# A change to a kernel

A Trainium2 kernel in Tile. Each change is traced through the code before it is run; then its result is given, and at the end why.

## The inputs

From the reference program:

~~~python
D_MODEL = 1024
BATCH = 1
SEQ = 512
DEPTH = 2
DEC_BATCH = 1
DEC_SEQ = 512
PAST_LEN = 128
GRID_W = 64
ROPE_THETA = 10000.0
EPS = 1e-6
NEG = -1e30
Q_BLOCK = 128
HEAD_DIM = 64
N_BRANCH = 4
BRANCH_W = 256
A_HEADS = 4
A_NOPE = 64
A_ROPE = 32
A_V = 64
A_Q_LORA = 256
A_KV_LORA = 128
A_IN = A_Q_LORA + A_KV_LORA + A_ROPE
B_HEADS = 4
B_KV = 2
B_IN = (B_HEADS + 2 * B_KV) * HEAD_DIM
C_HEADS = 4
C_KV = 2
C_WINDOW = 128
C_BLOCK = 128
C_IN = (C_HEADS + 2 * C_KV) * HEAD_DIM
D_HEADS = 4
D_KV = 2
D_GROUPS = ((128, 1), (512, 4), (2048, 16))
D_BLOCK = 64
D_GROUP_IN = (D_HEADS + 2 * D_KV) * HEAD_DIM
D_IN = len(D_GROUPS) * D_GROUP_IN
GATE_IN = N_BRANCH * BRANCH_W
MERGE_IN = N_BRANCH * D_MODEL
N_IN = A_IN + B_IN + C_IN + D_IN + GATE_IN + MERGE_IN
kernel_name = "hybrid_gated_parallel_encoder"
_drawn_inputs = setup_inputs
def setup_inputs(seed: int = 0) -> dict:
    key = jax.random.key(seed)
    ks = jax.random.split(key, 16)
    f = jnp.float32
    def gain(k, shape):
        return jnp.ones(shape, f) + 0.02 * jax.random.normal(k, shape, f)
    return {
        'x_prompt': jax.random.normal(ks[0], (BATCH, SEQ, D_MODEL), f),
        'x_sample': jax.random.normal(ks[1], (DEC_BATCH, DEC_SEQ, D_MODEL), f),
        'norm_in': gain(ks[2], (DEPTH, D_MODEL)),
        'w_in': jax.random.normal(ks[3], (DEPTH, D_MODEL, N_IN), f) * D_MODEL ** -0.5,
        'a_q_norm': gain(ks[4], (DEPTH, A_Q_LORA)),
        'w_q_up': jax.random.normal(ks[5], (DEPTH, A_Q_LORA, A_HEADS * (A_NOPE + A_ROPE)), f) * A_Q_LORA ** -0.5,
        'a_kv_norm': gain(ks[6], (DEPTH, A_KV_LORA)),
        'w_kv_up': jax.random.normal(ks[7], (DEPTH, A_KV_LORA, A_HEADS * (A_NOPE + A_V)), f) * A_KV_LORA ** -0.5,
        'b_q_norm': gain(ks[8], (DEPTH, HEAD_DIM)),
        'b_k_norm': gain(ks[9], (DEPTH, HEAD_DIM)),
        'c_sink': 0.5 * jax.random.normal(ks[10], (DEPTH, C_HEADS), f),
        'w_branch': jax.random.normal(ks[11], (DEPTH, N_BRANCH, BRANCH_W, D_MODEL), f) * BRANCH_W ** -0.5,
        'w_out': jax.random.normal(ks[12], (DEPTH, D_MODEL, D_MODEL), f) * D_MODEL ** -0.5,
        'final_norm': gain(ks[13], (D_MODEL,)),
    }
def setup_inputs(seed=0):
    import zlib
    import numpy as np
    out = dict(_drawn_inputs(seed))
    spreads = {}
    factors = {'norm_in': 8.0,
     'a_q_norm': 8.0,
     'a_kv_norm': 8.0,
     'b_q_norm': 8.0,
     'b_k_norm': 8.0,
     'c_sink': 8.0,
     'final_norm': 2.744}
    for name, (base, spread) in spreads.items():
        noise = np.random.default_rng([zlib.crc32(name.encode()), seed]).standard_normal(out[name].shape)
        drawn = base * np.exp(spread * noise) if base else spread * noise
        out[name] = __import__('jax').numpy.asarray(drawn.astype(out[name].dtype))
    for name, factor in factors.items():
        out[name] = (out[name] * factor).astype(out[name].dtype)
    return out
~~~

## The kernel

This version passes the check below. Parts that the changes do not touch are left out, as marked.

~~~python
import numpy as np
import concourse.bass as bass
import concourse.tile as tile
from concourse import bass_isa, mybir
from concourse._compat import with_exitstack
F32 = mybir.dt.float32
F32R = mybir.dt.float32r
AF = mybir.ActivationFunctionType
ALU = mybir.AluOpType
RED = bass_isa.ReduceOp
P = 128
T = 512
DM = 1024
NK = DM // P
DEPTH = 2
EPS = 1e-6
NEG = -1e30
SC_A = 96.0**-0.5
SC = 64.0**-0.5
T_D, T_A, T_B, T_C, T_Z, N_T = 0, 12, 15, 19, 23, 31
@with_exitstack
def trunk(ctx, tc, x0, x1, wp, wr, wu, wg, wb, wm, wo, vec, rope, msk, eye, y0, y1):
    nc = tc.nc
    sb = ctx.enter_context(tc.tile_pool(name="sb", bufs=1))
    pp = ctx.enter_context(tc.tile_pool(name="pp", bufs=1, space=bass.MemoryType.PSUM))
    dr = ctx.enter_context(tc.tile_pool(name="dr", bufs=1, space=bass.MemoryType.DRAM))
    mm, act = nc.tensor.matmul, nc.scalar.activation
    tt, stt = nc.vector.tensor_tensor, nc.vector.scalar_tensor_tensor
    ptt = nc.gpsimd.tensor_tensor
    uid = [0]
    share = [0, 0]
    def new(tag, shape, dt=F32, bufs=1):
        uid[0] += 1
        return sb.tile(shape, dt, tag=tag, name=f"{tag}_{uid[0]}", bufs=bufs)
    def bank(tag, bufs):
        uid[0] += 1
        return pp.tile([P, T], F32, tag=tag, name=f"{tag}_{uid[0]}", bufs=bufs)
    def pmm():
        return bank("mm", 4)
    def pss():
        return bank("ss", 2)
    def pso():
        return bank("so", 1)
    def pmi():
        return bank("mi", 1)
    def f(ap):
        return ap.bitcast(F32)
    ident = new("ident", [P, P])
    vecs = new("vecs", [P, vec.shape[1]])
    def vcol(l, j):
        c = l * 24 + j
        return vecs[:, c : c + 1]
    phalf = vecs[:, 59:60]
    ones = new("ones", [P, P])
    nc.vector.memset(ones, 1.0)
    heads = new("heads", [P, P])
    nc.vector.memset(heads, 0.0)
    for h in range(2):
        nc.vector.memset(heads[64 * h : 64 * h + 64, 64 * h : 64 * h + 64], 1.0)
    tabs = {}
    def load_tabs(names=None):
        for n, name in enumerate(("cos", "sin", "bcos", "bsin", "atab")):
            if name not in tabs and (names is None or name in names):
                tabs[name] = new(name, [P, T])
                nc.sync.dma_start(out=tabs[name], in_=rope[n])
        if names is not None:
            return
        nc.sync.dma_start(out=ident, in_=eye)
        tabs["band"] = new("band", [P, 384])
        nc.sync.dma_start(out=tabs["band"], in_=msk[:, 0:384])
        tabs["tri"] = new("tri", [P, 384])
        nc.sync.dma_start(out=tabs["tri"], in_=msk[:, 384:768])
        tabs["blk"] = new("blk", [P, P])
        nc.sync.dma_start(out=tabs["blk"], in_=msk[:, 768:896])
    def piece(src, n, into=None):
        raw = new("wr", [P, 640], F32, 3)
        nc.sync.dma_start(out=raw[:, :n], in_=src)
        if into is None:
            hi = new("wh", [P, 640], F32R, 4)
            lo = new("wl", [P, 640], F32R, 4)
        else:
            hi, lo = into[:, 0, :], into[:, 1, :]
        nc.scalar.copy(out=hi[:, :n], in_=raw[:, :n])
        share[1] += share[0]
        engine = tt if share[1] >= 6 else ptt
        share[1] %= 6
        engine(out=lo[:, :n], in0=raw[:, :n], in1=f(hi[:, :n]), op=ALU.subtract)
        return hi, lo
    def mm3(ps, wh, wl, xh, xl, first, last):
        mm(ps, wh, xh, start=first, stop=False)
        mm(ps, wh, xl, start=False, stop=False)
        mm(ps, wl, xh, start=False, stop=last)
    def project(ps, src, xn, extra=None, pieces=None, t=slice(0, T)):
        for h in range(2):
            wh, wl = pieces[h] if pieces else piece(src[h], src[h].shape[-1])
            for k in range(4):
                s = slice(k * P, (k + 1) * P)
                x = xn[4 * h + k]
                mm3(ps, wh[:, s], wl[:, s], x[:, 0, t], x[:, 1, t], h + k == 0, h * k == 3)
            if extra is not None:
                pb, yy = extra
                s = slice(4 * P, 5 * P)
                mm3(pb, wh[:, s], wl[:, s], yy[h][:, 0, :], yy[h][:, 1, :], h == 0, h == 1)
    def split(hi, lo, src):
        nc.scalar.copy(out=hi, in_=src)
        tt(out=lo, in0=src, in1=f(hi), op=ALU.subtract)
    def rstd(tiles, blocks, dim, tag="rs", pool=False, n=T):
        g = n // 32
        if pool:
            s = tiles[0]
            for t in tiles[1:]:
                tt(out=s, in0=s, in1=t, op=ALU.add)
            a = new("rs", [P, T], F32, 3)
            nc.gpsimd.partition_all_reduce(a[:, :n], s[:, :n], P, RED.add)
            inv = 1.0 / dim
        else:
            ps = pmi()
            for i, sq in enumerate(tiles):
                mm(ps[:, :n], blocks, sq[:, :n], start=i == 0, stop=i == len(tiles) - 1)
            a = new("rs", [P, T], F32, 3)
            act(out=a[:, :n], in_=ps[:, :n], func=AF.Copy, scale=1.0 / dim)
            inv = 1.0
        b = new("rs", [P, T], F32, 3)
        nc.vector.transpose(out=b[:, :n], in_=a[:, :n])
        ms = new("ms", [P, 16], F32, 2)
        nc.vector.tensor_scalar(out=ms[:, :g], in0=b[:, :n].rearrange("p (g j) -> p g j", j=32)[:, :, 0], scalar1=inv, scalar2=EPS, op0=ALU.mult, op1=ALU.add)
        rs = new("rstd", [P, 16], F32, 4)
        ptt(out=rs[:, :g], in0=ms[:, :g], in1=phalf.to_broadcast([P, g]), op=ALU.pow)
        a = new("rs", [P, T], F32, 3)
        nc.vector.tensor_copy(
            out=a[:, :n].rearrange("p (g j) -> p g j", j=32),
            in_=rs[:, :g].rearrange("p (g o) -> p g o", o=1).to_broadcast([P, g, 32]),
        )
        b = new(tag, [P, T], F32, {"rs": 3, "lr": 2}[tag])
        nc.vector.transpose(out=b[:, :n], in_=a[:, :n])
        return b
    def squares(acc, x, k, n=T, apart=False):
        if k == 0:
            acc = new("rx", [P, T], F32, 2)
            nc.scalar.square(out=acc[:, :n], in_=x)
            return acc
        sq = new("rs", [P, T], F32, 3)
        nc.scalar.square(out=sq[:, :n], in_=x)
        if apart:
            return [acc, sq]
        tt(out=acc[:, :n], in0=acc[:, :n], in1=sq[:, :n], op=ALU.add)
        return acc
    def rotary(ps, rows, cos, sin, g=None, gs=None):
        a, b = rows
        x = new("rx", [P, T], F32, 2)
        xs = new("rs", [P, T], F32, 3)
        if g is None:
            tt(out=x[a:b], in0=ps[a:b], in1=cos[a:b], op=ALU.mult)
# ... lines 154 to 162 left out
        tt(out=x[a:b], in0=x[a:b], in1=xs[a:b], op=ALU.add)
        return x
    def perm(ap, dil):
        if dil == 1:
            return ap
        return ap.rearrange("p (c i) -> p i c", c=dil)
    def nat(ap, dil):
        if dil == 1:
            return ap
        return ap.rearrange("p (i c) -> p i c", c=dil)
    def nat_c(ap, dil):
        return ap.rearrange("p (i c) -> p c i", c=dil)
    def pack_q(x, dil=1):
        q = new("qk", [P, 2, T], F32R, 8)
        for h in range(2):
            a = 64 * h
            o = 64 - a
            nc.scalar.copy(out=perm(q[a : a + 64, h, :], dil), in_=nat(x[a : a + 64], dil))
            tt(out=perm(q[o : o + 64, h, :], dil), in0=nat(x[a : a + 64], dil), in1=f(perm(q[a : a + 64, h, :], dil)), op=ALU.subtract)
        return q
    def pack_k(x, a, dil=1):
        k = new("qk", [P, 2, T], F32R, 8)
        own = 0 if a == 0 else 1
        src = nat(x[a : a + 64], dil)
        hi = perm(k[a : a + 64, own, :], dil)
        nc.scalar.copy(out=hi, in_=src)
        o = 64 - a
        nc.scalar.copy(out=perm(k[o : o + 64, 1 - own, :], dil), in_=src)
        tt(out=perm(k[o : o + 64, own, :], dil), in0=src, in1=f(hi), op=ALU.subtract)
        tt(out=perm(k[a : a + 64, 1 - own, :], dil), in0=src, in1=f(hi), op=ALU.subtract)
        return k
    def pack_v(ps):
        v = new("v", [P, 4, P], F32R, 4)
        split(v[:, :, 0:64], v[:, :, 64:128], ps)
        return v
    def flip(src, rows):
        ps = pmi()
        a, b = rows
        n = b - a
        for j in range(4):
            nc.tensor.transpose(ps[:, j * n : (j + 1) * n], src[a:b, j * P : (j + 1) * P], ident[a:b, a:b])
        return ps[:, : 4 * n].rearrange("p (j d) -> p j d", j=4)
    def head_norm(ps, x):
        sq = new("rs", [P, T], F32, 3)
        nc.scalar.square(out=sq, in_=ps)
        tt(out=x, in0=x, in1=rstd([sq], heads, 64), op=ALU.mult)
    def halves(w):
        n = w.shape[-1]
        hi = new("ph", [P, T], F32R, 6)
        lo = new("ph", [P, T], F32R, 6)
        split(hi[:, :n], lo[:, :n], w)
        return hi[:, :n], lo[:, :n]
    def top(t):
        m = new("mr", [P, T], F32, 4)
        nc.gpsimd.partition_all_reduce(m, t, P, RED.max)
        return m
    def total(t):
        s = new("mr", [P, T], F32, 4)
        nc.gpsimd.partition_all_reduce(s, t, P, RED.add)
        return s
    def finish(y, rows, o):
        a, b = rows
        u = new("u", [P, T], F32, 2)
        nc.scalar.copy(out=u[a:b], in_=o[64:128])
        tt(out=y[a:b], in0=o[0:64], in1=u[a:b], op=ALU.add)
    def gate(y, r0, r1, z, l):
        nc.scalar.copy(out=r0[64:128], in_=r1[64:128])
        nc.vector.reciprocal(out=r0, in_=r0)
        stt(out=r0, in0=z, scalar=0.5, in1=r0, op0=ALU.mult, op1=ALU.mult)
        tt(out=y, in0=y, in1=r0, op=ALU.mult)
        out = new("y", [P, 2, T], F32R, 3)
        split(out[:, 0, :], out[:, 1, :], y)
        return out
    def silu(ps):
        t = new("th", [P, T], F32, 2)
        act(out=t, in_=ps, func=AF.Tanh, scale=0.5)
        z = new("z", [P, T], F32, 2)
        stt(out=z, in0=t, scalar=1.0, in1=ps, op0=ALU.add, op1=ALU.mult)
        return z
    def dense_head(scores, v, scale):
        s = new("s", [P, 4 * T], F32, 2)
        for j in range(4):
            ps = pss()
            scores(ps, j)
            act(out=s[:, j * T : (j + 1) * T], in_=ps, func=AF.Copy, scale=scale)
        t = new("mr", [P, T], F32, 4)
        tt(out=t, in0=s[:, 0:T], in1=s[:, T : 2 * T], op=ALU.max)
        for j in (2, 3):
            tt(out=t, in0=t, in1=s[:, j * T : (j + 1) * T], op=ALU.max)
        m = top(t)
        for c in range(2):
            w = s[:, c * 2 * T : (c + 1) * 2 * T]
            w3 = w.rearrange("p (j q) -> p j q", j=2)
            tt(out=w3, in0=w3, in1=m.rearrange("p (o q) -> p o q", o=1).to_broadcast([P, 2, T]), op=ALU.subtract)
            act(out=w, in_=w, func=AF.Exp)
        o = pso()
        for j in range(4):
            w = s[:, j * T : (j + 1) * T]
            ph, pl = halves(w)
            mm(o, v[:, j, :], ph, start=j == 0, stop=False)
            mm(o, v[:, j, :], pl, start=False, stop=j == 3)
        t = new("mr", [P, T], F32, 4)
        ptt(out=t, in0=s[:, 0:T], in1=s[:, T : 2 * T], op=ALU.add)
        for j in (2, 3):
            ptt(out=t, in0=t, in1=s[:, j * T : (j + 1) * T], op=ALU.add)
        return o, total(t)
    def pair_scores(ps, k, ks, q):
        mm(ps, k[:, 0, ks], q, start=True, stop=False)
        mm(ps, k[:, 1, ks], q, start=False, stop=True)
    def dense_pair(q, k, v, z, l):
        y = new("yf", [P, T], F32, 1)
        rr = []
        for h in range(2):
            def scores(ps, j, h=h):
                pair_scores(ps, k, slice(j * P, (j + 1) * P), q[:, h, :])
            o, rs = dense_head(scores, v, SC)
            finish(y, (64 * h, 64 * h + 64), o)
            rr.append(rs)
        return gate(y, rr[0], rr[1], z, l)
    C_OFF = (0, 256, 640, 1024, 1280)
    C_Q = ((0, 256), (0, 384), (128, 512), (256, 512))
    C_M = ((128, 384), (0, 384), (0, 384), (0, 256))
    def window_pair(q, k, v, z, l, sink):
        ss = [new("s", [P, 4 * T], F32, 2) for _ in range(2)]
        for j in range(4):
            a, b = C_Q[j]
            ks = slice(j * P, (j + 1) * P)
            ma, mb = C_M[j]
            if b - a == 256:
                ps = pss()
                pair_scores(ps.rearrange("p (h q) -> p h q", h=2), k, ks, q[:, :, a:b])
                got = [ps[:, 0:256], ps[:, 256:512]]
            else:
                got = []
                for h in range(2):
                    ps = pss()
                    pair_scores(ps[:, : b - a], k, ks, q[:, h, a:b])
                    got.append(ps[:, : b - a])
            for h in range(2):
                stt(out=ss[h][:, C_OFF[j] : C_OFF[j + 1]], in0=got[h], scalar=SC, in1=tabs["tri"][:, ma:mb], op0=ALU.mult, op1=ALU.add)
        y = new("yf", [P, T], F32, 1)
        rr = []
        for h in range(2):
            s = ss[h]
            def fold(eng, op):
                t = new("mr", [P, T], F32, 4)
                eng(out=t[:, 0:256], in0=s[:, 0:256], in1=s[:, 256:512], op=op)
                eng(out=t[:, 256:512], in0=s[:, 1024:1280], in1=s[:, 768:1024], op=op)
                eng(out=t[:, 256:384], in0=t[:, 256:384], in1=s[:, 512:640], op=op)
                eng(out=t[:, 128:256], in0=t[:, 128:256], in1=s[:, 640:768], op=op)
                return t
            m = top(fold(tt, ALU.max))
            nc.vector.tensor_scalar(out=m, in0=m, scalar1=sink[h], scalar2=None, op0=ALU.max)
            for j in range(4):
                a, b = C_Q[j]
                w = s[:, C_OFF[j] : C_OFF[j + 1]]
                tt(out=w, in0=w, in1=m[:, a:b], op=ALU.subtract)
            for c in (0, 640):
                act(out=s[:, c : c + 640], in_=s[:, c : c + 640], func=AF.Exp)
            act(out=m, in_=m, func=AF.Exp, scale=-1.0, bias=sink[h])
            o = pso()
            for n, j in enumerate((1, 2, 0, 3)):
                a, b = C_Q[j]
                w = s[:, C_OFF[j] : C_OFF[j + 1]]
                ph, pl = halves(w)
                mm(o[:, a:b], v[:, j, :], ph, start=n == 0, stop=False, skip_group_check=True)
                mm(o[:, a:b], v[:, j, :], pl, start=False, stop=n == 3, skip_group_check=True)
            finish(y, (64 * h, 64 * h + 64), o)
            rs = total(fold(tt, ALU.add))
            tt(out=rs, in0=rs, in1=m, op=ALU.add)
            rr.append(rs)
        return gate(y, rr[0], rr[1], z, l)
    D_Q = ((0, 256), (256, 512), (64, 320), (192, 448))
    D_K = (0, 3, 1, 2)
    def dilated_pair(qs, ks_, vs, z, l):
        ss = [new("s", [P, 4 * T], F32, 2) for _ in range(2)]
        band, blk = tabs["band"], tabs["blk"]
        moff = (128, 0, 64, 64)
        for n in range(4):
            a, b = D_Q[n]
            j = D_K[n]
            ps = pss()
            pair_scores(ps.rearrange("p (h q) -> p h q", h=2), ks_[0], slice(j * P, (j + 1) * P), qs[0][:, :, a:b])
            for h in range(2):
                stt(out=ss[h][:, n * 256 : n * 256 + 256], in0=ps[:, h * 256 : h * 256 + 256], scalar=SC, in1=band[:, moff[n] : moff[n] + 256], op0=ALU.mult, op1=ALU.add)
        for gi in (1, 2):
            mask = (band[:, 128:256] if gi == 1 else blk).rearrange("p (o q) -> p o q", o=1).to_broadcast([P, 2, P])
            for half in range(2):
                ps = pss()
                for c in range(2):
                    sl = slice((half * 2 + c) * P, (half * 2 + c + 1) * P)
                    pair_scores(ps[:, c * 256 : c * 256 + 256].rearrange("p (h q) -> p h q", h=2), ks_[gi], sl, qs[gi][:, :, sl])
                p4 = ps.rearrange("p (c h q) -> p c h q", c=2, h=2)
                base = 512 + gi * 512 + half * 256
                for h in range(2):
                    stt(out=ss[h][:, base : base + 256].rearrange("p (c q) -> p c q", c=2), in0=p4[:, :, h, :], scalar=SC, in1=mask, op0=ALU.mult, op1=ALU.add)
        rr, tots = [], []
        for h in range(2):
            s = ss[h]
            s4, s16 = s[:, 1024:1536], s[:, 1536:2048]
            def fold(eng, op):
                t = new("mr", [P, T], F32, 4)
                eng(out=nat(t, 4), in0=nat(s[:, 0:512], 4), in1=perm(s4, 4), op=op)
                eng(out=nat(t, 16), in0=nat(t, 16), in1=perm(s16, 16), op=op)
                eng(out=t[:, 64:320], in0=t[:, 64:320], in1=s[:, 512:768], op=op)
                eng(out=t[:, 192:448], in0=t[:, 192:448], in1=s[:, 768:1024], op=op)
                return t
            m = top(fold(tt, ALU.max))
            tt(out=s[:, 0:512], in0=s[:, 0:512], in1=m, op=ALU.subtract)
            tt(out=s[:, 512:768], in0=s[:, 512:768], in1=m[:, 64:320], op=ALU.subtract)
            tt(out=s[:, 768:1024], in0=s[:, 768:1024], in1=m[:, 192:448], op=ALU.subtract)
            act(out=s[:, 0:1024], in_=s[:, 0:1024], func=AF.Exp)
            for gi, dil in ((1, 4), (2, 16)):
                w = s[:, 512 + gi * 512 : 1024 + gi * 512]
                w3 = w.rearrange("p (c i) -> p c i", c=dil)
                tt(out=w3, in0=w3, in1=nat_c(m, dil), op=ALU.subtract)
            act(out=s[:, 1024:2048], in_=s[:, 1024:2048], func=AF.Exp)
            tots.append(fold(ptt, ALU.add))
        acc = []
        for h in range(2):
            s = ss[h]
            o = pso()
            for n, jj in enumerate((0, 1, 2, 3)):
                a, b = D_Q[jj]
                if jj % 2 == 0:
                    ph, pl = halves(s[:, jj * 256 : jj * 256 + 512])
                pc = (jj % 2) * 256
                mm(o[:, a:b], vs[0][:, D_K[jj], :], ph[:, pc : pc + 256], start=n == 0, stop=False, skip_group_check=True)
                mm(o[:, a:b], vs[0][:, D_K[jj], :], pl[:, pc : pc + 256], start=False, stop=n == 3, skip_group_check=True)
            ac = new("u", [P, T], F32, 2)
            nc.scalar.copy(out=ac, in_=o)
            acc.append(ac)
        for gi, dil in ((1, 4), (2, 16)):
            for half in range(2):
# ... lines 397 to 401 left out
                for h in range(2):
                    w = ss[h][:, base : base + 256].rearrange("p (c q) -> p c q", c=2)
                    nc.scalar.copy(out=ph4[:, :, h, :], in_=w)
                    tt(out=pl4[:, :, h, :], in0=w, in1=f(ph4[:, :, h, :]), op=ALU.subtract)
                o = pso()
                for c in range(2):
                    sl = slice(c * 256, c * 256 + 256)
                    mm(o[:, sl], vs[gi][:, half * 2 + c, :], ph[:, sl], start=True, stop=False)
                    mm(o[:, sl], vs[gi][:, half * 2 + c, :], pl[:, sl], start=False, stop=True)
                for h in range(2):
                    if gi == 1:
                        ov = o.rearrange("p (c h q) -> p c h q", c=2, h=2)[:, :, h, :]
                        av = nat_c(acc[h], 4)[:, half * 2 : half * 2 + 2, :]
                        tt(out=av, in0=ov, in1=av, op=ALU.add)
                    else:
                        for c in range(2):
                            ov = o[:, c * 256 + h * 128 : c * 256 + h * 128 + 128].rearrange("p (c i) -> p c i", c=4)
                            b0 = (half * 2 + c) * 4
                            av = nat_c(acc[h], 16)[:, b0 : b0 + 4, :]
                            tt(out=av, in0=ov, in1=av, op=ALU.add)
        y = new("yf", [P, T], F32, 1)
        for h in range(2):
            d = 64 * h
            nc.scalar.copy(out=y[d : d + 64], in_=acc[h][64:128] if h == 0 else acc[h][0:64])
            tt(out=y[d : d + 64], in0=y[d : d + 64], in1=acc[h][d : d + 64], op=ALU.add)
            rr.append(total(tots[h]))
        return gate(y, rr[0], rr[1], z, l)
    saved = [None, None]
    def load(l, q_, xin, yout):
        src = xin if l == 0 else saved[q_]
        xt = []
        for h in range(2):
            xl = new("s", [P, 4 * T], F32, 2)
            nc.scalar.dma_start(out=xl.rearrange("p (k t) -> p k t", k=4), in_=src[:, 4 * h : 4 * h + 4, :])
            xt += [xl[:, k * T : (k + 1) * T] for k in range(4)]
        return xt
    def normalise(l, xt, bc, both):
        xn = []
        for k in range(NK):
            t = xt[k]
            stt(out=t, in0=t, scalar=vcol(l, k), in1=bc, op0=ALU.mult, op1=ALU.mult)
            x = new(f"xn{k}", [P, 2, T], F32R)
            nc.scalar.copy(out=x[:, 0, :], in_=t)
            (ptt if both and k % 2 else tt)(out=x[:, 1, :], in0=t, in1=f(x[:, 0, :]), op=ALU.subtract)
            xn.append(x)
        return xn
    def prepare(l, *args):
        xt = load(l, *args)
        acc = None
        for k in range(NK):
            acc = squares(acc, xt[k], k)
        return normalise(l, xt, rstd([acc], ones, DM, pool=True), False)
    def begin(xin):
        nc.scalar.dma_start(out=vecs, in_=vec)
        warm = new("ms", [P, 16], F32, 2)
        act(out=warm, in_=ones[:, 0:16], func=AF.Exp)
        src = wp[0, T_D + 6 * 1]
        early = [new("s", [P, 4 * T], F32, 2) for _ in range(2)]
        xt = [early[k // 4][:, (k % 4) * T : (k % 4 + 1) * T] for k in range(NK)]
        xg, pieces, acc = [], [], None
        for k in range(NK):
            nc.sync.dma_start(out=xt[k], in_=xin[:, k, :])
            if k % 4 == 0:
                pieces.append(piece(src[k // 4], 512))
            x = new("qk", [P, 2, T], F32R, 8)
            act(out=x[:, 0, :], in_=xt[k], func=AF.Copy, scale=vcol(0, k))
            stt(out=x[:, 1, :], in0=xt[k], scalar=vcol(0, k), in1=f(x[:, 0, :]), op0=ALU.mult, op1=ALU.subtract)
            xg.append(x)
            acc = squares(acc, xt[k], k)
        load_tabs(("cos", "sin"))
        bc = rstd([acc], ones, DM, "lr")
        ct, st = new("u", [P, T], F32, 2), new("u", [P, T], F32, 2)
        xn = normalise(0, xt, bc, True)
        ptt(out=ct, in0=tabs["cos"], in1=bc, op=ALU.mult)
        ptt(out=st, in0=tabs["sin"], in1=bc, op=ALU.mult)
        return xn, (xg, pieces, ct, st, bc)
    def layer(l, q_, xin, last_out, xn, ahead, early=None):
        def ptile(n, x=xn, pieces=None):
            ps = pmm()
            project(ps, wp[l, n], x, pieces=pieces)
            return ps
        def zpair(i, g):
            return silu(ptile(T_Z + 2 * i + g))
# ... lines 485 to 517 left out
        def proj_pairs(base, ct, st, norms=None):
            out_q = []
            for g in range(2):
# ... lines 521 to 523 left out
                else:
                    x = rotary(ps, (0, P), ct, st, norms[0], norms[1])
                    head_norm(ps, x)
                out_q.append(pack_q(x))
            ps = ptile(base + 2)
            if norms is None:
                x = rotary(ps, (0, P), ct, st)
            else:
                x = rotary(ps, (0, P), ct, st, norms[2], norms[3])
                head_norm(ps, x)
            ks = [pack_k(x, 0), pack_k(x, 64)]
            ps = ptile(base + 3)
            vt = new("rs", [P, T], F32, 3)
            nc.scalar.copy(out=vt, in_=ps)
            vp = flip(vt, (0, P))
            vs = [pack_v(vp[:, :, 64 * g : 64 * g + 64]) for g in range(2)]
            return out_q, ks, vs
        def latents():
            lat, sqs = [], []
            for j in range(3):
                ps = ptile(T_A + j)
                t = new("qk", [P, 2, T], F32R, 8)
                g = vcol(l, 8 + j)
                act(out=t[:, 0, :], in_=ps, func=AF.Copy, scale=g)
                stt(out=t[:, 1, :], in0=ps, scalar=g, in1=f(t[:, 0, :]), op0=ALU.mult, op1=ALU.subtract)
                sq = new("rs", [P, T], F32, 3)
                nc.scalar.square(out=sq, in_=ps)
                lat.append(t)
                sqs.append(sq)
                if j == 1:
                    rq = rstd(sqs, ones, 256, "lr", pool=True)
            rkv = rstd(sqs[2:], ones, 128, "lr", pool=True)
            raw = new("wr", [P, 640], F32, 3)
            nc.sync.dma_start(out=raw[:, :512], in_=wr[l])
            pair = [new("wh", [P, 640], F32R, 4) for _ in range(2)]
            for c in range(2):
                w = pair[c][:, :512].rearrange("p (k n c) -> p k n c", k=4, n=2)
                r = raw[:, 256 * c : 256 * c + 256].rearrange("p (k c) -> p k c", k=4)
                nc.scalar.copy(out=w[:, :, 0, :], in_=r)
                ptt(out=w[:, :, 1, :], in0=r, in1=f(w[:, :, 0, :]), op=ALU.subtract)
            ps = pmm()
            for k in range(NK):
                for c in range(2):
                    mm(ps, pair[k // 4][:, (k % 4) * P : (k % 4) * P + P], xn[k][:, c, :], start=k + c == 0, stop=k * c == NK - 1)
            x = new("rx", [P, T], F32, 2)
            xs = new("rs", [P, T], F32, 3)
            nc.scalar.copy(out=xs[0:64], in_=ps[64:128])
            tt(out=xs[0:64], in0=xs[0:64], in1=ps[0:64], op=ALU.add)
            tt(out=x[64:96], in0=xs[0:32], in1=tabs["atab"][0:32], op=ALU.mult)
            tt(out=xs[64:96], in0=xs[32:64], in1=tabs["atab"][32:64], op=ALU.mult)
            tt(out=x[64:96], in0=x[64:96], in1=xs[64:96], op=ALU.add)
            kr = new("qk", [P, 2, T], F32R, 8)
            split(kr[64:96, 0, :], kr[64:96, 1, :], x[64:96])
            return lat, kr, rq, rkv
        def up(h, lat, kr, rq, rkv):
            wh, wl = piece(wu[l, h], 384)
            ps = pmm()
            for k in range(2):
                s = slice(k * P, (k + 1) * P)
                mm3(ps, wh[:, s], wl[:, s], lat[k][:, 0, :], lat[k][:, 1, :], k == 0, k == 1)
            x = new("rx", [P, T], F32, 2)
            xs = new("rs", [P, T], F32, 3)
            tt(out=x, in0=ps, in1=rq, op=ALU.mult)
            tt(out=xs[64:96], in0=x[96:128], in1=tabs["atab"][96:128], op=ALU.mult)
            tt(out=x[64:96], in0=x[64:96], in1=tabs["atab"][64:96], op=ALU.mult)
            tt(out=x[64:96], in0=x[64:96], in1=xs[64:96], op=ALU.add)
            q = new("qk", [P, 2, T], F32R, 8)
            split(q[0:96, 0, :], q[0:96, 1, :], x[0:96])
            ps = pmm()
            mm3(ps, wh[:, 256:384], wl[:, 256:384], lat[2][:, 0, :], lat[2][:, 1, :], True, True)
            x = new("rx", [P, T], F32, 2)
            tt(out=x, in0=ps, in1=rkv, op=ALU.mult)
            k = new("qk", [P, 2, T], F32R, 8)
            split(k[0:64, 0, :], k[0:64, 1, :], x[0:64])
            nc.scalar.copy(out=k[64:96, :, :], in_=f(kr[64:96, :, :]))
            v = pack_v(flip(x, (64, 128)))
            return q, k, v
        def latent_pair(g, lat, z):
            y = new("yf", [P, T], F32, 1)
            rr = []
            for h in range(2):
                q, k, v = up(2 * g + h, *lat)
                def scores(ps, j, q=q, k=k):
                    s = slice(j * P, (j + 1) * P)
                    mm3(ps, k[0:96, 0, s], k[0:96, 1, s], q[0:96, 0, :], q[0:96, 1, :], True, True)
                o, rs = dense_head(scores, v, SC_A)
                finish(y, (64 * h, 64 * h + 64), o)
                rr.append(rs)
            return gate(y, rr[0], rr[1], z, l)
        def merge(i, yy, a=0, b=NK):
            for m in range(a, b):
                ps, pb = pmm(), pmm()
                project(ps, wm[l, i, m], xn, (pb, yy))
                th = new("th", [P, T], F32, 2)
                act(out=th, in_=ps, func=AF.Tanh, scale=0.5)
                stt(out=th, in0=th, scalar=1.0, in1=pb, op0=ALU.add, op1=ALU.mult)
                tt(out=merged[m], in0=merged[m], in1=th, op=ALU.add)
        def G(a, b):
            for m in range(a, b):
                ps = pmm()
                project(ps, wg[l, m], xn)
                merged[m] = new(f"mg{m}", [P, T], F32)
                act(out=merged[m], in_=ps, func=AF.Tanh, scale=0.5)
        def BR(a, b):
            yy = [st["D", 0], st["D", 1]]
            for m in range(a, b, 2):
                wh, wl = piece(wb[l, m // 2], 512)
                for c in range(2):
                    pb = pmm()
                    for k in range(2):
                        s = slice((2 * c + k) * P, (2 * c + k + 1) * P)
                        mm3(pb, wh[:, s], wl[:, s], yy[k][:, 0, :], yy[k][:, 1, :], k == 0, k == 1)
                    x = merged[m + c]
                    stt(out=x, in0=x, scalar=1.0, in1=pb, op0=ALU.add, op1=ALU.mult)
        st = {}
        def D(g):
            d = proj_d(g)
            st["D", g] = dilated_pair(*d, zpair(3, g), l)
        def LAT():
            st["lat"] = latents()
        def A(g):
            st["A", g] = latent_pair(g, st["lat"], zpair(0, g))
        def PB():
            st["b"] = proj_pairs(T_B, tabs["bcos"], tabs["bsin"], [vcol(l, j) for j in (11, 12, 13, 14)])
        def B(g):
            q, k, v = st["b"]
            st["B", g] = dense_pair(q[g], k[g], v[g], zpair(1, g), l)
        def PC():
            st["c"] = proj_pairs(T_C, tabs["cos"], tabs["sin"])
        def C(g):
            q, k, v = st["c"]
            st["C", g] = window_pair(q[g], k[g], v[g], zpair(2, g), l, [vcol(l, 16 + 2 * g), vcol(l, 17 + 2 * g)])
        def M(n, a, b):
            merge("ABC".index(n), [st[n, 0], st[n, 1]], a, b)
# ... lines 658 to 694 left out
        if l < DEPTH - 1:
            saved[q_] = dr.tile([P, NK, T], F32, tag=f"x{q_}", name=f"x{q_}")
        last = l == DEPTH - 1
        n = T // 2 if last and q_ == 1 else T
        res = [new(f"mg{m}", [P, T], F32) for m in range(NK)]
        kept = {}
        for c in range(0, T, n):
            t = slice(c, c + n)
            acc = None
            for i, m in enumerate(range(NK) if c == 0 else (6, 7, 2, 3, 4, 5, 0, 1)):
                old = new("u", [P, T], F32, 2)
                nc.scalar.dma_start(out=old[:, :n], in_=old_x[:, m, t])
                ps = pmm()
                share[0] = 0 if n == T else (6, 0)[c > 0]
                if n < T and m not in kept:
                    kept[m] = []
                    for h in range(2):
                        into = new(f"xn{(2 * m + h) % 8}", [P, 2, T], F32R) if c == 0 and 2 <= m < 6 else None
                        kept[m].append(piece(wo[l, m, h], 512, into))
                project(ps[:, :n], wo[l, m], ms, pieces=kept.get(m), t=t)
                if m < 2:
                    kept.pop(m, None)
                x = res[m][:, t]
                tt(out=x, in0=ps[:, :n], in1=old[:, :n], op=ALU.add)
                if last:
                    acc = squares(acc, x, i, n, apart=c > 0 and i == NK - 1)
                    act(out=x, in_=x, func=AF.Copy, scale=vecs[:, 48 + m : 49 + m])
                else:
                    nc.sync.dma_start(out=saved[q_][:, m, :], in_=x)
            if last:
                bc = rstd(acc if type(acc) is list else [acc], ones, DM, pool=(c == 0), n=n)
                for k in range(NK):
                    x = res[k][:, t]
                    (ptt if k % 3 == 2 else tt)(out=x, in0=x, in1=bc[:, :n], op=ALU.mult)
                    (nc.sync if k % 2 else nc.scalar).dma_start(out=last_out[:, k, t], in_=x)
        return nxt
    passes = [(l, q_, x, y) for l in range(DEPTH) for q_, x, y in ((0, x0, y0), (1, x1, y1))]
    xn, early = begin(x0)
    for n, args in enumerate(passes):
        def ahead(n=n):
            return prepare(*passes[n + 1]) if n + 1 < len(passes) else None
        xn = layer(*args, xn, ahead, early)
        early = None
def _constants():
    f32 = np.float32
    pos = np.arange(T, dtype=f32)
    def tab(p, half):
        fr = np.power(f32(10000.0), (-np.arange(half, dtype=f32) * f32(2.0) / f32(2 * half)).astype(f32)).astype(f32)
        ang = (fr[:, None] * p[None, :]).astype(f32)
        return np.cos(ang.astype(np.float64)).astype(f32), np.sin(ang.astype(np.float64)).astype(f32)
# ... lines 745 to 749 left out
    cc, sc = tab(cols, 16)
    bc, bs = np.concatenate([cr, cc]), np.concatenate([sr, sc])
    bcos = np.concatenate([bc, bc, bc, bc])
    bsin = np.concatenate([-bs, bs, -bs, bs])
    ca, sa = tab(pos, 16)
# ... lines 755 to 767 left out
    tiles = []
# ... lines 769 to 783 left out
def _axial():
    h = np.arange(16)
    return np.concatenate([h, 32 + h, 16 + h, 48 + h])
def _tiles(w, n):
    kk = w.shape[0] // P // 2
    return w.reshape(2, kk, P, n, P).transpose(3, 0, 2, 1, 4).reshape(n, 2, P, kk * P)
def kernel(x_prompt, x_sample, norm_in, w_in, a_q_norm, w_q_up, a_kv_norm, w_kv_up,
# ... lines 791 to 801 left out
    def packed(x):
        return con(x[0].T.reshape(NK, P, T).transpose(1, 0, 2))
# ... lines 804 to 822 left out
    for l in range(DEPTH):
# ... lines 824 to 827 left out
        for j, g in enumerate((b_q_norm[l], b_k_norm[l])):
            v[:, 11 + 2 * j] = np.tile(g[ax], 2)
            v[:, 12 + 2 * j] = np.tile(g[ax][sw], 2)
# ... lines 831 to 839 left out
    args = [nc.dram_tensor(k, a.shape, mybir.dt.from_np(a.dtype), kind="ExternalInput").ap() for k, a in arrays.items()]
    outs = [nc.dram_tensor(n, (P, NK, T), F32, kind="ExternalOutput").ap() for n in ("y0", "y1")]
# ... lines 842 to 844 left out
    def unpacked(n):
        return con(np.asarray(got[n]).reshape(P, NK, T).transpose(2, 1, 0).reshape(1, T, DM))
    return unpacked("y0"), unpacked("y1")
~~~

## The check

Each version is built for the chip and then run in the instruction-level simulator with its race detector on. The run must end, and the outputs must be finite and agree with the reference within bounds. A version can fail by a data race, a semaphore race, a deadlock, NaN or inf, wrong values, a read of memory that it has not written, or a refusal by the build. The simulator fills memory that was never written with NaN and refuses most reads of bytes that still belong to an earlier tile. Tile gives a tile its slot at its first write; tiles of one tag take their slots in the order in which the code first writes them, while other ready work may be reordered; a deadlock over slots is found when the kernel is built. The race detector takes semaphore waits and drains, with what follows from them, as order. Queue order serves between TensorE's matmuls and transposes, except in the row-tile case below; on another engine it does not order a compute instruction's write after an earlier compute instruction's read, whatever the distance. It also counts as data races, when nothing orders them, two engines on one PSUM bank and 32-partition quadrant, reads included; two matmuls from different row tiles of one tiling mode into one bank and quadrant; and two Pool instructions in which different Q7 cores both read or both write the same 16 partitions, the cores being counted from each operand's start partition. A wait on an engine's compute instruction covers its earlier compute instructions. Most reads of SBUF or PSUM bytes last written under another tensor's name are refused, padding included.

## Change 1, to the kernel above

~~~diff
--- before.py
+++ after.py
@@ -1,13 +1,12 @@
 import numpy as np
 import concourse.bass as bass
 import concourse.tile as tile
-from concourse import bass_isa, mybir
+from concourse import mybir
 from concourse._compat import with_exitstack
 F32 = mybir.dt.float32
 F32R = mybir.dt.float32r
 AF = mybir.ActivationFunctionType
 ALU = mybir.AluOpType
-RED = bass_isa.ReduceOp
 P = 128
 T = 512
 DM = 1024
@@ -36,13 +35,13 @@
         uid[0] += 1
         return pp.tile([P, T], F32, tag=tag, name=f"{tag}_{uid[0]}", bufs=bufs)
     def pmm():
-        return bank("mm", 4)
+        return bank("mm", 3)
     def pss():
         return bank("ss", 2)
     def pso():
         return bank("so", 1)
     def pmi():
-        return bank("mi", 1)
+        return bank("mi", 2)
     def f(ap):
         return ap.bitcast(F32)
     ident = new("ident", [P, P])
@@ -51,8 +50,10 @@
         c = l * 24 + j
         return vecs[:, c : c + 1]
     phalf = vecs[:, 59:60]
-    ones = new("ones", [P, P])
-    nc.vector.memset(ones, 1.0)
+    frame = new("frame", [P, 2 * P])
+    nc.vector.memset(frame, 0.0)
+    nc.vector.memset(frame[:, 64:192], 1.0)
+    ones, sides = frame[:, 64:192], (frame[:, 128:256], frame[:, 0:128])
     heads = new("heads", [P, P])
     nc.vector.memset(heads, 0.0)
     for h in range(2):
@@ -104,22 +105,14 @@
     def split(hi, lo, src):
         nc.scalar.copy(out=hi, in_=src)
         tt(out=lo, in0=src, in1=f(hi), op=ALU.subtract)
-    def rstd(tiles, blocks, dim, tag="rs", pool=False, n=T):
+    def rstd(tiles, blocks, dim, tag="rs", n=T):
         g = n // 32
-        if pool:
-            s = tiles[0]
-            for t in tiles[1:]:
-                tt(out=s, in0=s, in1=t, op=ALU.add)
-            a = new("rs", [P, T], F32, 3)
-            nc.gpsimd.partition_all_reduce(a[:, :n], s[:, :n], P, RED.add)
-            inv = 1.0 / dim
-        else:
-            ps = pmi()
-            for i, sq in enumerate(tiles):
-                mm(ps[:, :n], blocks, sq[:, :n], start=i == 0, stop=i == len(tiles) - 1)
-            a = new("rs", [P, T], F32, 3)
-            act(out=a[:, :n], in_=ps[:, :n], func=AF.Copy, scale=1.0 / dim)
-            inv = 1.0
+        ps = pmi()
+        for i, sq in enumerate(tiles):
+            mm(ps[:, :n], blocks, sq[:, :n], start=i == 0, stop=i == len(tiles) - 1)
+        a = new("rs", [P, T], F32, 3)
+        act(out=a[:, :n], in_=ps[:, :n], func=AF.Copy, scale=1.0 / dim)
+        inv = 1.0
         b = new("rs", [P, T], F32, 3)
         nc.vector.transpose(out=b[:, :n], in_=a[:, :n])
         ms = new("ms", [P, 16], F32, 2)
@@ -213,21 +206,38 @@
         split(hi[:, :n], lo[:, :n], w)
         return hi[:, :n], lo[:, :n]
     def top(t):
+        ps = pmi()
+        for j in range(4):
+            nc.tensor.transpose(ps[:, j * P : (j + 1) * P], t[:, j * P : (j + 1) * P], ident)
+        mx = new("mx", [P, 4], F32, 2)
+        nc.vector.tensor_reduce(out=mx, in_=ps.rearrange("p (j k) -> p j k", j=4), op=ALU.max, axis=mybir.AxisListType.X)
+        dg = new("mr", [P, T], F32, 4)
+        tt(
+            out=dg.rearrange("p (j k) -> p j k", j=4),
+            in0=ident.rearrange("p (o k) -> p o k", o=1).to_broadcast([P, 4, P]),
+            in1=mx.rearrange("p (j o) -> p j o", o=1).to_broadcast([P, 4, P]),
+            op=ALU.mult,
+        )
+        ps = pmi()
+        mm(ps, ones, dg, start=True, stop=True)
+        return ps
+    def kept(ps):
         m = new("mr", [P, T], F32, 4)
-        nc.gpsimd.partition_all_reduce(m, t, P, RED.max)
+        nc.scalar.copy(out=m, in_=ps)
         return m
-    def total(t):
-        s = new("mr", [P, T], F32, 4)
-        nc.gpsimd.partition_all_reduce(s, t, P, RED.add)
-        return s
+    def total(t0, t1):
+        ps = pmi()
+        mm(ps, sides[0], t0, start=True, stop=False)
+        mm(ps, sides[1], t1, start=False, stop=True)
+        return ps
     def finish(y, rows, o):
         a, b = rows
         u = new("u", [P, T], F32, 2)
         nc.scalar.copy(out=u[a:b], in_=o[64:128])
         tt(out=y[a:b], in0=o[0:64], in1=u[a:b], op=ALU.add)
-    def gate(y, r0, r1, z, l):
-        nc.scalar.copy(out=r0[64:128], in_=r1[64:128])
-        nc.vector.reciprocal(out=r0, in_=r0)
+    def gate(y, sums, z, l):
+        r0 = new("mr", [P, T], F32, 4)
+        nc.vector.reciprocal(out=r0, in_=sums)
         stt(out=r0, in0=z, scalar=0.5, in1=r0, op0=ALU.mult, op1=ALU.mult)
         tt(out=y, in0=y, in1=r0, op=ALU.mult)
         out = new("y", [P, 2, T], F32R, 3)
@@ -249,7 +259,7 @@
         tt(out=t, in0=s[:, 0:T], in1=s[:, T : 2 * T], op=ALU.max)
         for j in (2, 3):
             tt(out=t, in0=t, in1=s[:, j * T : (j + 1) * T], op=ALU.max)
-        m = top(t)
+        m = kept(top(t))
         for c in range(2):
             w = s[:, c * 2 * T : (c + 1) * 2 * T]
             w3 = w.rearrange("p (j q) -> p j q", j=2)
@@ -265,7 +275,7 @@
         ptt(out=t, in0=s[:, 0:T], in1=s[:, T : 2 * T], op=ALU.add)
         for j in (2, 3):
             ptt(out=t, in0=t, in1=s[:, j * T : (j + 1) * T], op=ALU.add)
-        return o, total(t)
+        return o, t
     def pair_scores(ps, k, ks, q):
         mm(ps, k[:, 0, ks], q, start=True, stop=False)
         mm(ps, k[:, 1, ks], q, start=False, stop=True)
@@ -278,7 +288,7 @@
             o, rs = dense_head(scores, v, SC)
             finish(y, (64 * h, 64 * h + 64), o)
             rr.append(rs)
-        return gate(y, rr[0], rr[1], z, l)
+        return gate(y, total(*rr), z, l)
     C_OFF = (0, 256, 640, 1024, 1280)
     C_Q = ((0, 256), (0, 384), (128, 512), (256, 512))
     C_M = ((128, 384), (0, 384), (0, 384), (0, 256))
@@ -311,8 +321,9 @@
                 eng(out=t[:, 256:384], in0=t[:, 256:384], in1=s[:, 512:640], op=op)
                 eng(out=t[:, 128:256], in0=t[:, 128:256], in1=s[:, 640:768], op=op)
                 return t
-            m = top(fold(tt, ALU.max))
-            nc.vector.tensor_scalar(out=m, in0=m, scalar1=sink[h], scalar2=None, op0=ALU.max)
+            ps = top(fold(tt, ALU.max))
+            m = new("mr", [P, T], F32, 4)
+            nc.vector.tensor_scalar(out=m, in0=ps, scalar1=sink[h], scalar2=None, op0=ALU.max)
             for j in range(4):
                 a, b = C_Q[j]
                 w = s[:, C_OFF[j] : C_OFF[j + 1]]
@@ -328,10 +339,13 @@
                 mm(o[:, a:b], v[:, j, :], ph, start=n == 0, stop=False, skip_group_check=True)
                 mm(o[:, a:b], v[:, j, :], pl, start=False, stop=n == 3, skip_group_check=True)
             finish(y, (64 * h, 64 * h + 64), o)
-            rs = total(fold(tt, ALU.add))
-            tt(out=rs, in0=rs, in1=m, op=ALU.add)
-            rr.append(rs)
-        return gate(y, rr[0], rr[1], z, l)
+            rr.append((fold(ptt, ALU.add), m))
+        ps = total(rr[0][0], rr[1][0])
+        sums = rr[0][1]
+        for h in range(2):
+            c = slice(64 * h, 64 * h + 64)
+            tt(out=sums[c], in0=ps[c], in1=rr[h][1][c], op=ALU.add)
+        return gate(y, sums, z, l)
     D_Q = ((0, 256), (256, 512), (64, 320), (192, 448))
     D_K = (0, 3, 1, 2)
     def dilated_pair(qs, ks_, vs, z, l):
@@ -356,7 +370,7 @@
                 base = 512 + gi * 512 + half * 256
                 for h in range(2):
                     stt(out=ss[h][:, base : base + 256].rearrange("p (c q) -> p c q", c=2), in0=p4[:, :, h, :], scalar=SC, in1=mask, op0=ALU.mult, op1=ALU.add)
-        rr, tots = [], []
+        tots = []
         for h in range(2):
             s = ss[h]
             s4, s16 = s[:, 1024:1536], s[:, 1536:2048]
@@ -367,7 +381,7 @@
                 eng(out=t[:, 64:320], in0=t[:, 64:320], in1=s[:, 512:768], op=op)
                 eng(out=t[:, 192:448], in0=t[:, 192:448], in1=s[:, 768:1024], op=op)
                 return t
-            m = top(fold(tt, ALU.max))
+            m = kept(top(fold(tt, ALU.max)))
             tt(out=s[:, 0:512], in0=s[:, 0:512], in1=m, op=ALU.subtract)
             tt(out=s[:, 512:768], in0=s[:, 512:768], in1=m[:, 64:320], op=ALU.subtract)
             tt(out=s[:, 768:1024], in0=s[:, 768:1024], in1=m[:, 192:448], op=ALU.subtract)
@@ -424,8 +438,7 @@
             d = 64 * h
             nc.scalar.copy(out=y[d : d + 64], in_=acc[h][64:128] if h == 0 else acc[h][0:64])
             tt(out=y[d : d + 64], in0=y[d : d + 64], in1=acc[h][d : d + 64], op=ALU.add)
-            rr.append(total(tots[h]))
-        return gate(y, rr[0], rr[1], z, l)
+        return gate(y, total(*tots), z, l)
     saved = [None, None]
     def load(l, q_, xin, yout):
         src = xin if l == 0 else saved[q_]
@@ -450,7 +463,7 @@
         acc = None
         for k in range(NK):
             acc = squares(acc, xt[k], k)
-        return normalise(l, xt, rstd([acc], ones, DM, pool=True), False)
+        return normalise(l, xt, rstd([acc], ones, DM), False)
     def begin(xin):
         nc.scalar.dma_start(out=vecs, in_=vec)
         warm = new("ms", [P, 16], F32, 2)
@@ -551,8 +564,8 @@
                 lat.append(t)
                 sqs.append(sq)
                 if j == 1:
-                    rq = rstd(sqs, ones, 256, "lr", pool=True)
-            rkv = rstd(sqs[2:], ones, 128, "lr", pool=True)
+                    rq = rstd(sqs, ones, 256, "lr")
+            rkv = rstd(sqs[2:], ones, 128, "lr")
             raw = new("wr", [P, 640], F32, 3)
             nc.sync.dma_start(out=raw[:, :512], in_=wr[l])
             pair = [new("wh", [P, 640], F32R, 4) for _ in range(2)]
@@ -609,7 +622,7 @@
                 o, rs = dense_head(scores, v, SC_A)
                 finish(y, (64 * h, 64 * h + 64), o)
                 rr.append(rs)
-            return gate(y, rr[0], rr[1], z, l)
+            return gate(y, total(*rr), z, l)
         def merge(i, yy, a=0, b=NK):
             for m in range(a, b):
                 ps, pb = pmm(), pmm()
@@ -722,7 +735,7 @@
                 else:
                     nc.sync.dma_start(out=saved[q_][:, m, :], in_=x)
             if last:
-                bc = rstd(acc if type(acc) is list else [acc], ones, DM, pool=(c == 0), n=n)
+                bc = rstd(acc if type(acc) is list else [acc], ones, DM, n=n)
                 for k in range(NK):
                     x = res[k][:, t]
                     (ptt if k % 3 == 2 else tt)(out=x, in0=x, in1=bc[:, :n], op=ALU.mult)
~~~

### Trace

1. The hunks, in order.
   - The `bass_isa` import and `RED` go.
   - Tag `mm` falls from 4 to 3 banks and `mi` rises from 1 to 2.
   - `ones` becomes `frame[:, 64:192]`, and `sides` is two more views of `frame` [128, 256].
   - `rstd` loses its Pool branch.
   - `top` becomes four transposes, a reduce into new tag `mx`, a diagonal in `mr`, and a matmul into `mi`. `kept` copies that to `mr`. `total` takes two tiles and returns a bank.
   - `gate` takes one `sums` operand and a fresh `mr` tile.
   - `dense_head`, `dense_pair`, `window_pair`, `dilated_pair` and `latent_pair` are adapted; the window sum fold moves to `ptt`.
   - The `rstd` calls in `prepare`, `latents` and the output drop `pool`.

2. Names. No printed line still uses `RED` or `bass_isa`. The layer body assigns `kept = {}`, which is local to `layer`. The new function `kept` is called only from `dense_head` and `dilated_pair`, which resolve it in `trunk`. No collision arises.

3. PSUM. Banks total 3 + 2 + 1 + 2 = 8, and each [128, 512] fp32 tile is one 2 KiB bank. The Trainium skill's PSUM page gives 8, so the space is exact. With `mm` at 3, `merge` holds `ps` and `pb`; `BR`, `G`, `up` and the printed `proj_pairs` hold one at a time. The body of `proj_d` is left out, so its count is not visible; nothing printed needs four.

4. Does SBUF still fit? Bytes per partition:
   - `ident` 512, `vecs` 240 if 60 columns, `frame` 1024, `heads` 512: 2288.
   - Five tables 10240, `band`, `tri`, `blk` 3584: 16112.
   - `wr` 7680, `wh` 10240, `wl` 10240: 44272.
   - `rs` 6144, `rx` 4096, `ms` 128, `rstd` 256, `lr` 4096: 58992.
   - `qk` 32768, `v` 8192, `ph` 12288, `mr` 8192: 120432.
   - `u` 4096, `y` 12288, `th` 4096, `z` 4096, `s` 16384, `yf` 2048: 163440.
   - `xn` 32768, `mg` 16384: 212592.
   - `mx` is 16 bytes, 32 if padded, twice: 212656; padding `vecs` to 256 gives 212672.
   Against 208 KiB = 212992, 320 bytes remain. This is the tightest number. Parts are left out, but another 2 KiB tag would already have overfilled the earlier version. The sum fits with 32-byte padding; a coarser one would not leave this room.

5. `top` by hand. Transpose j writes `ps[:, j*128:(j+1)*128]`, so `ps[p, j, k] = t[k, 128j+p]`. The reduce over X gives `mx[p, j]`, the maximum over keys for query 128j+p. `dg[p, j, k] = ident[p, k] * mx[p, j]`. The ones matmul sums over p: every output row at column 128j+k is `mx[k, j]`. For j = 0, k = 5 it is query 5; for j = 3, k = 127 it is query 511. Masked scores near -1e30 are finite, and zero times them is zero. The values are right.

6. Is `ident` written before the first `top`? `load_tabs()` issues its DMA before those of `band` and `tri`, and `dilated_pair` needs `band` before its first fold. The call is in left-out lines, but the same call supplies both, and the tile dependency holds the transposes until the DMA lands. All 512 columns of `t` are written by each fold: window pieces 0:256 and 256:512, dilated `nat(t, 4)` in full. No unwritten byte is read.

7. `total`. `frame` is 1 in columns 64..191. `sides[0]` = columns 128..255: first 64 ones, last 64 zeros. `sides[1]` = columns 0..127: first 64 zeros, last 64 ones. The first matmul, `start=True`, puts sum0 in rows 0..63 and zero in 64..127; the second adds zero above and sum1 below. That equals the removed copy of `r1[64:128]` into `r0`. Both matmuls use all rows and the same tile position, so no row-tile conflict exists.

8. Window sums. `sums = rr[0][1]` is head 0's exp(sink - m). Trip h = 0 writes rows 0..63 in place; h = 1 writes rows 64..127 from `rr[1][1][64:128]` and the lower half of the bank. No row still needed is overwritten. `m` is produced from PSUM by `tensor_scalar` with one PSUM tensor input and a pointer scalar, which VectorE may do. `fold(ptt, ADD)` touches only SBUF, on all 128 partitions from partition 0, so each Q7 core keeps its own 16.

9. Could `mr` (4 slots) deadlock? Window, head 0: t, dg, m0, sum0; t and dg die at their PE reads. Head 1: sum0 and m0 live, t1 and dg1 make four; m1 takes a freed slot; sum1 makes {m0, sum0, m1, sum1}, exactly four. `total` then frees both sums before `gate` writes `r0`. Dense: sum0 lives through head 1 beside t1, dg1, m1; t1 is freed before sum1. A strictly rotating slot would put sum1 on sum0, but the earlier code kept `rs` of head 0 in the same fourth position, so freed slots are what is taken. Dilated: `tots[0]` beside t1, dg1, m1 also fits.

10. `mi` with two slots: `top` holds the transposed bank, then the result; the reduce needs only the first. `flip`, `rstd` and `total` hold one each. Progress in code order always exists. TensorE writes against VectorE or ScalarE reads of one bank are tile dependencies, so no bank collision is left open.

11. `rstd`. In `latents` at j = 1, sq0 and sq1 hold two `rs` slots; the matmuls read both, `a` takes the third, then `b` and the second `a` reuse freed ones. ScalarE scales by 1/dim and `inv` is 1.0, so the mean is unchanged. `sqs[2:]` holds the third square. For the last half, n = 256 and a two-entry list become two accumulating matmuls into `ps[:, :256]`.

12. Legality. `reciprocal` reads PSUM in dense, dilated and latent gates, and SBUF in the window; its output is SBUF. `dg` has two SBUF inputs starting at partition 0. GpSimd receives no PSUM operand.

13. Weighing: no ordering, value or slot fault was found. The riskiest place is the SBUF total, closed by 212672 against 212992; next is the four-slot `mr` count, closed by `total` releasing both sums before `gate`. The forecast is a pass, with remaining doubt in the space margin and the unseen `proj_d`.

Verdict before the run: it passes the check (chance of passing: 80 in 100).

### Result

The version passed the check. It also gave the right result on a Trainium2 chip.

## Why change 1 passed

A near version was refused by the build:

~~~text
ValueError: Not enough space for pool "sb" with 208.1875 kb per partition, max_allocated=0 in MemoryType.SB. There was 207.8740234375 kb per partition left
  Pool allocated at kernel.py:23
  line 858, in kernel: trunk(tc, *args, *outs)
~~~

From that version to this one:

~~~diff
--- before.py
+++ after.py
@@ -51,14 +51,12 @@
         return vecs[:, c : c + 1]
     phalf = vecs[:, 59:60]
-    ones = new("ones", [P, P])
-    nc.vector.memset(ones, 1.0)
+    frame = new("frame", [P, 2 * P])
+    nc.vector.memset(frame, 0.0)
+    nc.vector.memset(frame[:, 64:192], 1.0)
+    ones, sides = frame[:, 64:192], (frame[:, 128:256], frame[:, 0:128])
     heads = new("heads", [P, P])
     nc.vector.memset(heads, 0.0)
     for h in range(2):
         nc.vector.memset(heads[64 * h : 64 * h + 64, 64 * h : 64 * h + 64], 1.0)
-    sides = new("sides", [P, 2, P])
-    nc.vector.memset(sides, 0.0)
-    for h in range(2):
-        nc.vector.memset(sides[:, h, 64 * h : 64 * h + 64], 1.0)
     tabs = {}
     def load_tabs(names=None):
@@ -230,6 +228,6 @@
     def total(t0, t1):
         ps = pmi()
-        mm(ps, sides[:, 0, :], t0, start=True, stop=False)
-        mm(ps, sides[:, 1, :], t1, start=False, stop=True)
+        mm(ps, sides[0], t0, start=True, stop=False)
+        mm(ps, sides[1], t1, start=False, stop=True)
         return ps
     def finish(y, rows, o):
~~~

The place where this could most easily have broken is the size of pool `sb`. The near version was refused because the pool asked for 208.1875 KiB, 213184 bytes per partition, with 207.8740234375 KiB, 212863 bytes, left. It was 321 bytes over.

That version kept `ones` (512 bytes) and a separate tile `new("sides", [P, 2, P])` (1024 bytes). This version replaces both by `frame = new("frame", [P, 2 * P])`, 1024 bytes. The 512 bytes saved bring the pool to 212672, which leaves 191.

The views keep the values. `memset(frame[:, 64:192], 1.0)` makes `frame[:, 64:192]` all ones. `frame[:, 128:256]` is 64 ones then 64 zeros, and `frame[:, 0:128]` is the reverse. So in `total` the first matmul puts head 0's sum in rows 0 to 63, and the second adds head 1's in rows 64 to 127.

The deciding rule is the allocator's, from the message: the pool must fit what is left. The Trainium skill's SBUF page gives about 208 KiB usable, 129 bytes above the message's figure if read as exact.

The kernel before the change had `ones` and neither `sides` nor `mx`, 576 bytes less than this version, so its space was not in question.

The trace in hindsight. Step 4 decided it: its total of 212672 bytes equals the near version's 213184 less 512.

Step 4 is false in "Against 208 KiB = 212992, 320 bytes remain": the message gives 212863 bytes, so 191 remain. Step 13 is false in "closed by 212672 against 212992" for the same reason; 212672 still fits.

The result settles the padding doubt in step 4, the four `mr` slots of step 9, and the three `mm` banks against the unseen `proj_d` in step 3. Steps 3, 4 and 6 rested partly on left-out lines: `proj_d`'s bank count, the absence of further tags, and the `load_tabs()` call.

To carry over. When a change adds constant tiles to an SBUF pool that is almost full, add the pool up in bytes with padding and compare it with the space the allocator reports, since a rounded 208 KiB can overstate it by more than a hundred bytes. Where constants are overlapping views of one tile, check each view's columns against the memsets.
